# A change to a kernel

A Trainium2 kernel in Tile. Each change is traced through the code before it is run; then its result is given, and at the end why.

## The inputs

From the reference program:

~~~python
D_MODEL = 1024
BATCH = 1
SEQ = 2048
DEPTH = 1
N_MEM = 256
CONV_WIDTH = D_MODEL // 2
CONV_KERNEL = 31
RET_WIDTH = D_MODEL - CONV_WIDTH
RET_HEADS = 4
RET_HEAD_DIM = RET_WIDTH // RET_HEADS
RET_CHUNK = 128
ROPE_BASE = 10000.0
IN_COLS = 2 * CONV_WIDTH + 4 * RET_WIDTH
SPLITS = (CONV_WIDTH, 2 * CONV_WIDTH, 2 * CONV_WIDTH + RET_WIDTH,
          2 * CONV_WIDTH + 2 * RET_WIDTH, 2 * CONV_WIDTH + 3 * RET_WIDTH)
XATTN_HEADS = 4
XATTN_HEAD_DIM = D_MODEL // XATTN_HEADS
D_FF = 4 * D_MODEL
LN_EPS = 1e-5
DN_ALPHA = (2.0 * DEPTH) ** 0.25
DN_BETA = (8.0 * DEPTH) ** -0.25
kernel_name = "deepnorm_conformer_retention_hybrid"
_first_inputs = setup_inputs
_narrow_inputs = setup_inputs
~~~

The reference program's inputs, by name, type and shape:

~~~text
x: float32 [1, 2048, 1024]
mem: float32 [1, 256, 1024]
w_in: float32 [1, 1024, 3072]
conv_w: float32 [1, 31, 512]
conv_b: float32 [1, 512]
conv_ln_g: float32 [1, 512]
conv_ln_b: float32 [1, 512]
ret_gn_g: float32 [1, 512]
ret_gn_b: float32 [1, 512]
w_out: float32 [1, 1024, 1024]
ln1_g: float32 [1, 1024]
ln1_b: float32 [1, 1024]
w_xq: float32 [1, 1024, 1024]
w_xk: float32 [1, 1024, 1024]
w_xv: float32 [1, 1024, 1024]
w_xo: float32 [1, 1024, 1024]
ln2_g: float32 [1, 1024]
ln2_b: float32 [1, 1024]
w_up: float32 [1, 1024, 4096]
w_down: float32 [1, 4096, 1024]
ln3_g: float32 [1, 1024]
ln3_b: float32 [1, 1024]
~~~

## The kernel

This version passes the check below. Parts that the changes do not touch are left out, as marked.

~~~python
import math
from contextlib import ExitStack
import numpy as np
import concourse.bass as bass
import concourse.tile as tile
from concourse import mybir
from concourse.masks import make_identity
from concourse._compat import with_exitstack
F32 = mybir.dt.float32
F32R = mybir.dt.float32r
AF = mybir.ActivationFunctionType
ALU = mybir.AluOpType
PSUM = bass.MemoryType.PSUM
P = 128
D = 1024
S = 2048
KT = D // P
# ... lines 18 to 23 left out
NMEM = 256
XH = 4
# ... lines 26 to 31 left out
BUFS = {"V": 3, "W": 1, "X": 16, "Ya": 10, "Yb": 6, "Z": 8, "R": 4, "B": 2, "Ha": 2, "Hb": 3, "Hc": 3}
@with_exitstack
def hybrid_layer(ctx: ExitStack, tc: tile.TileContext, a: dict, out: bass.AP):
    nc = tc.nc
    sp = nc.sync
    ordered = {"pe": False, "rest": False}
    def follow(ins, other):
        tc.add_manual_dep(ins.ins, other.ins.name,
                          mybir.DependencyInfo(mybir.DependencyClass.NoSync, mybir.DependencyReason.DATA),
                          reason="order as written")
    class Engine:
        def __init__(self, eng, kind):
            self.eng, self.kind, self.last = eng, kind, None
        def __getattr__(self, name):
            fn = getattr(self.eng, name)
            def op(*args, **kw):
                ins = fn(*args, **kw)
                if ordered[self.kind]:
                    if self.last is not None:
                        follow(ins, self.last)
                    self.last = ins
                return ins
            return op
    pe = Engine(nc.tensor, "pe")
    dve, act, pool = (Engine(e, "rest") for e in (nc.vector, nc.scalar, nc.gpsimd))
    scratch = ctx.enter_context(tc.tile_pool(name="scratch", bufs=1, space=bass.MemoryType.DRAM))
    cu_d = scratch.tile([4, P, S], F32, name="cu_d")
    rt_d = scratch.tile([4, P, S], F32, name="rt_d")
# ... lines 60 to 66 stand in the diff
    const = ctx.enter_context(tc.tile_pool(name="const", bufs=1))
    small = ctx.enter_context(tc.tile_pool(name="small", bufs=4))
    slots = ctx.enter_context(tc.tile_pool(name="slots", bufs=1))
    psum = ctx.enter_context(tc.tile_pool(name="psum", bufs=1, space=PSUM))
    def sb(tag, shape, name, dtype=F32):
        return slots.tile(shape, dtype, name=name, tag=tag, bufs=BUFS[tag])
    def pp(name, cols=512):
        return psum.tile([P, cols], F32, name=name, tag="p", bufs=3)
    def pt_(name):
        return psum.tile([P, 512], F32, name=name, tag="t", bufs=1)
    def psm(name, cols=512):
        return psum.tile([P, cols], F32, name=name, tag="s", bufs=2)
    def pw(name):
        return psum.tile([P, 512], F32, name=name, tag="w", bufs=2)
    last_load = [None]
    def load(dst, src):
        i = sp.dma_start(dst, src)
        if last_load[0] is not None:
            follow(i, last_load[0])
        last_load[0] = i
        return i
    ident = const.tile([P, P], F32, name="ident")
    make_identity(nc, ident)
# ... lines 90 to 94 left out
        pe.matmul(ps, lhsT=lhsT, rhs=rhs, start=start, stop=stop, **kw)
    def transpose(dst, src):
        pe.transpose(dst, src, ident)
# ... lines 98 to 101 left out
    def run(units, hooks):
        hooks = sorted(hooks, key=lambda q: q[0])
        for i, unit in enumerate(units):
            while hooks and hooks[0][0] <= i:
                hooks.pop(0)[1]()
            unit()
        for _, fn in hooks:
            fn()
    def lo_pool(lo, raw, hi):
        shape = raw.shape
        if len(shape) == 2 and shape[1] > 512:
            for o in range(0, shape[1], 512):
                lo_pool(lo[:, o:o + 512], raw[:, o:o + 512], hi[:, o:o + 512])
        elif len(shape) == 3 and shape[1] * shape[2] > 512:
            for o in range(0, shape[1], shape[1] // 2):
                q = slice(o, o + shape[1] // 2)
                pool.tensor_tensor(lo[:, q, :], raw[:, q, :], hi[:, q, :].bitcast(F32), op=ALU.subtract)
        else:
            pool.tensor_tensor(lo, raw, hi.bitcast(F32), op=ALU.subtract)
    def lo_dve(lo, raw, hi):
        dve.tensor_tensor(lo, raw, hi.bitcast(F32), op=ALU.subtract)
    def half_stats(src, st, i):
        if st is None:
            st = small.tile([P, 2, 6], F32, name="st", tag="st")
        dve.bn_stats(st[:, i, :], src[:, i * 512:(i + 1) * 512])
        return st
    def mean_rstd(src, width, st=None):
        n = width // 512
        if st is None:
            for i in range(n):
                st = half_stats(src, st, i)
# ... lines 133 to 140 left out
    def norm_late(z, st=None):
        mv, rs = mean_rstd(z, D, st)
# ... lines 143 to 145 left out
    def affine(z, g, b, dst, cut=512):
        for eng, sl in ((dve, slice(0, cut)), (pool, slice(cut, 1024)))[:1 if cut == D else 2]:
            eng.tensor_tensor(z[:, sl], z[:, sl], g[:, sl], op=ALU.mult)
            eng.tensor_tensor(z[:, sl], z[:, sl], b[:, sl], op=ALU.add)
        return sp.dma_start(dst, z)
    def layer_norm(z, g, b, dst):
        norm(z)
        return affine(z, g, b, dst)
    def layer_norm_last(z, g, b, dst, st):
        mv, rs = mean_rstd(z, D, st)
# ... lines 156 to 161 left out
        for q in (slice(0, 352), slice(352, 704)):
            dve.scalar_tensor_tensor(z[:, q], z[:, q], mv[:, 0:1], g[:, q], op0=ALU.subtract, op1=ALU.mult)
            dve.scalar_tensor_tensor(z[:, q], z[:, q], rs, b[:, q], op0=ALU.mult, op1=ALU.add)
            sp.dma_start(dst[:, q], z[:, q])
# ... lines 166 to 174 left out
    def load_consts():
        load(convw, a["conv_w"])
        load(convb, a["conv_b"])
        load(mask, a["mask"])
        load(vsc, a["vsc"])
        load(epsn, a["epsn"])
        load(gng, a["ret_gn_g"])
        load(gnb, a["ret_gn_b"])
# ... lines 183 to 187 left out
    def pump(n):
        for _ in range(n):
# ... lines 190 to 193 left out
            q.pop(0)()
# ... lines 195 to 198 left out
    def queue_conv(h, c, tb, u):
# ... lines 200 to 208 left out
        def last():
            tap(TAPS - 1)
            ev = sb("Z", [P, 512], "cev")
            act.copy(ev, state["acc"])
            t0 = h * T + o
            sp.dma_start(cu_d[c, :, t0:t0 + 512], ev)
        pending.append([first] + [lambda k=k: tap(k) for k in range(1, TAPS - 1)] + [last])
    feed = []
    fed = [0, 0]
    def raw_ahead(upto):
        while fed[0] < min(upto, len(feed)):
            feed[fed[0]].append(feed[fed[0]][0]())
            fed[0] += 1
    def split_next():
        raw_ahead(fed[1] + 4)
        _, split, raw = feed[fed[1]]
        fed[1] += 1
        split(raw)
    def feed_x(h, tb, k):
        def go():
            raw = sb("R", [P, 2, 512], "xraw")
            t0 = h * T + tb * 512
            load(raw, a["xT"][:, k:k + 2, t0:t0 + 512])
            return raw
        def split(raw):
            hi = sb("X", [P, 2, 512], "xhi", F32R)
            lo = sb("X", [P, 2, 512], "xlo", F32R)
            act.copy(hi, raw)
            (lo_pool if h else lo_dve)(lo, raw, hi)
            xall.setdefault((h, tb), []).append((hi, lo))
        feed.append([go, split])
    def feed_w(i, k):
        def go():
            raw = sb("R", [P, 2, 384], "wraw")
            _, c, part = groups[i]
            load(raw, a["w_in"][c + 4 * part][:, k:k + 2, :])
            return raw
        def split(raw):
            hi = sb("Ya" if k < 6 else "Yb", [P, 2, 384], "whi", F32R)
            lo = sb("Ya" if k < 4 else "Yb", [P, 2, 384], "wlo", F32R)
            act.copy(hi, raw)
            lo_pool(lo, raw, hi)
            wq.setdefault(i, []).append((hi, lo))
        feed.append([go, split])
    def feed_out(k):
        def go():
            raw = sb("R", [P, D], "worw")
            load(raw, a["w_out"][k])
            return raw
        def split(raw):
            hi = sb("X", [P, D], "wohi", F32R)
            lo = sb("X", [P, D], "wolo", F32R)
            act.copy(hi, raw)
            (lo_dve if k < 4 and k % 2 else lo_pool)(lo, raw, hi)
            wout[k] = (hi, lo)
        feed.append([go, split])
    cd = [(1.0 - 2.0 ** (-5 - i)) ** P for i in range(HEADS)]
    states = sb("Z", [P, 2, HEADS, P], "states")
# ... lines 267 to 271 left out
    def head_tile(h, hd, tt, wg, sg, gn, extra):
# ... lines 273 to 277 left out
        ps = pp("pjh", 384)
        def unit(k):
            xh, xl = xt[k // 2]
            wh, wl = wg[k // 2]
            passes(ps, xh[:, k % 2, tk], xl[:, k % 2, tk], wh[:, k % 2, :], wl[:, k % 2, :], k == 0, k == KT - 1)
        run([lambda k=k: unit(k) for k in range(KT)], stages() + extra + taps(2 if (h, hd) == (NH - 1, 3) and tt > 3 else 4 if tt else 2, 8))
# ... lines 284 to 291 left out
        vt = aux[:, 2, :]
        act.activation(vt, ps[:, 256:384], AF.Copy, scale=vsc[:, hd:hd + 1])
# ... lines 294 to 296 left out
        new, old = states[:, gi % 2, hd, :], states[:, (gi + 1) % 2, hd, :]
        sT = aux[:, 3, :]
        j = tt % 4
        if j == 0:
            gn["yr"] = sb("B", [P, 2, 512], "yr")
# ... lines 302 to 305 left out
        def s1():
# ... lines 307 to 309 left out
            act.copy(qkT, pt[:, 0:256])
            psW = psm("psW", P)
            matmul(psW, qk[:, P:2 * P], vt, True, True)
            if gi == 0:
                act.copy(new, psW)
            else:
                dve.scalar_tensor_tensor(new, old, cd[hd], psW, op0=ALU.mult, op1=ALU.add)
        def s2():
            psS = psm("psS", P)
            matmul(psS, qkT[:, P:2 * P], qkT[:, 0:P], True, True)
            dve.scalar_tensor_tensor(sT, psS, 1.0 / cd[hd], mask, op0=ALU.mult, op1=ALU.mult)
            later.append((2, s3))
        def s3():
            psY = psm("psY", P)
            matmul(psY, sT, vt, True, gi == 0)
            if gi:
                matmul(psY, qkT[:, 0:P], old, False, True)
            act.copy(ysb[:, j * P:(j + 1) * P], psY)
# ... lines 328 to 332 left out
            pool.tensor_tensor(rs4, mv4[:, :, 1], epsn[:, hd:hd + 1].broadcast_to([P, 4]), op=ALU.add)
            pool.tensor_tensor(rs4, rs4, mhalf, op=ALU.pow)
            gn["rs"] = rs4
            later.append((1, s4))
        def s4():
            rs4 = gn["rs"]
            for i in range(4):
                y = ysb[:, i * P:(i + 1) * P]
                dve.tensor_scalar(y, y, mv4[:, i, 0:1], rs4[:, i:i + 1], op0=ALU.subtract, op1=ALU.mult)
            later.append((6, s5))
        def s5():
# ... lines 344 to 347 left out
            act.activation(r, pyt, AF.Identity, scale=gng[:, hd:hd + 1], bias=gnb[:, hd:hd + 1])
# ... lines 349 to 351 left out
            sp.dma_start(rt_d[hd, :, t0:t0 + 512], r)
        later.append((4, s1))
        later.append((8, s2))
    NT = S // P
    wout = {}
    def bcast(tag, names, width):
        t = sb(tag, [P, len(names), width], "bc_" + names[0])
        for i, n in enumerate(names):
            load(t[:, i, :], a[n].partition_broadcast(P))
        return [t[:, i, :] for i in range(len(names))]
# ... lines 362 to 365 left out
    def load_b(tt):
        if tt % 2 == 0:
            t0 = tt * P
            for nm, src in (("c", cu_d), ("r", rt_d)):
                blk[nm, tt] = blk[nm, tt + 1] = sb("Ya", [P, 4, 256], nm + "blk")
                load(blk[nm, tt], src[:, :, t0:t0 + 256].rearrange("c p t -> p c t"))
        xr = sb("Z", [P, D], "xr")
        load(xr, a["x"][tt * P:(tt + 1) * P, :])
        ready[tt] = [xr]
    def prep_b(tt, bank):
        cblk = blk.pop(("c", tt))
# ... lines 377 to 381 left out
    def prep_b1(tt):
        xr, pt, mv, rs = ready[tt]
        rblk = blk.pop(("r", tt))
        clg, clb = clgb
        tk = slice((tt % 2) * P, (tt % 2 + 1) * P)
        hhi = sb("Yb", [P, KT, P], "hhi", F32R)
        hlo = sb("Yb", [P, KT, P], "hlo", F32R)
        z = sb("Ha", [P, CW], "z")
        dve.scalar_tensor_tensor(z, pt, mv[:, 0:1], clg, op0=ALU.subtract, op1=ALU.mult)
# ... lines 391 to 393 left out
        act.copy(hhi[:, 4:8, :], rblk[:, :, tk])
        lo_pool(hlo[:, 4:8, :], rblk[:, :, tk], hhi[:, 4:8, :])
# ... lines 396 to 398 left out
    def prep_b2(tt):
        xr, hhi, hlo, z, _ = ready[tt]
# ... lines 401 to 404 left out
        l2 = hlo[:, 0:4, :].rearrange("p c t -> p (c t)")
        act.mul(h2, pb, 0.5)
        dve.scalar_tensor_tensor(l2, pb, 0.5, h2.bitcast(F32), op0=ALU.mult, op1=ALU.subtract)
    def out_b(tt, hooks):
        xr, hhi, hlo = ready.pop(tt)[:3]
        ps = [pp("po") for _ in range(2)]
        def unit(n, i):
# ... lines 412 to 414 left out
            passes(ps[n], hhi[:, k, :], hlo[:, k, :], whi[:, sl], wlo[:, sl], i == 0, i == KT - 1)
            if i == KT - 1:
# ... lines 417 to 419 left out
        else:
            seq = [(n, i) for n in range(2) for i in range(KT)]
        run([lambda q=q: unit(*q) for q in seq], hooks)
        layer_norm(xr, l1g, l1b, x1_d[tt * P:(tt + 1) * P, :])
    def load_cln():
        clgb.extend(bcast("Ya", ["conv_ln_g", "conv_ln_b"], CW))
# ... lines 426 to 431 left out
    def load_mem():
        for k in range(0, KT, 4):
            raw = sb("R", [P, 4, NMEM], "mraw")
            load(raw, a["memT"][:, k:k + 4, :])
            hi = sb("Ya", [P, 4, NMEM], "mhi", F32R)
            lo = sb("Ya", [P, 4, NMEM], "mlo", F32R)
            act.copy(hi, raw)
            lo_pool(lo, raw, hi)
            mem.append((hi, lo))
    def load_c(w, i, dve_lo, tag="Yb"):
        raw = sb("R", [P, D], "craw")
        load(raw, a[w][i])
        hi = sb(tag, [P, D], "chi", F32R)
        lo = sb(tag, [P, D], "clo", F32R)
        act.copy(hi, raw)
        (lo_dve if dve_lo else lo_pool)(lo, raw, hi)
        return hi, lo
    KP = range(0, KT, 2)
# ... lines 450 to 462 left out
    for _ in range(2 * len(KP)):
# ... lines 464 to 466 left out
    for gi, (h, c, part) in enumerate(groups):
        wg = wq.pop(gi)
        if part == 0:
            u = sb("Z", [P, TAPS - 1 + T], "u")
# ... lines 471 to 474 left out
            sg = sb("Z", [P, T], "sg")
            for tb in range(2):
                ps = [pp("pj") for _ in range(3)]
                th = sb("Z", [P, 2, 512], "th")
                o = TAPS - 1 + tb * 512
                def proj(j, k):
# ... lines 481 to 483 left out
                    passes(ps[j], wh[:, k % 2, w], wl[:, k % 2, w], xh[:, k % 2, :], xl[:, k % 2, :],
                           k == 0, k == KT - 1)
                if gi == 0 and tb == 0:
                    seq = [(j, k) for k in range(KT) for j in (1, 0, 2)]
                else:
                    seq = [(j, k) for j in (1, 0, 2) for k in range(KT)]
# ... lines 490 to 503 left out
        else:
            gn = {}
            for tt in range(T // P):
                last = h == NH - 1 and c == 3
                hooks = tail_hooks(tt) if last else []
                if (tt < 4 and not last) or (tt >= 4 and c == 3):
                    hooks.append((2, split_next))
# ... lines 511 to 513 left out
    for tt in range(NT):
# ... lines 515 to 517 left out
        if tt == 0:
# ... lines 519 to 521 left out
            hooks += [(n, lambda: [fn() for _, fn in stages()]) for n in (9, 12, 15)]
            l1g, l1b = [bcast("B", [n], D)[0] for n in ("ln1_g", "ln1_b")]
# ... lines 524 to 528 left out
        if tt + 1 < NT:
            hooks.append((9, lambda tt=tt: prep_b2(tt + 1)))
# ... lines 531 to 534 left out
        if tt == NT - 4:
            load_mem()
            cw.append(load_c("w_xk", 0, False))
        if tt == NT - 2:
            cw.append(load_c("w_xk", 1, True, "Ya"))
            cw.append(load_c("w_xk", 2, False, "Ya"))
    ordered["pe"] = False
    kvT = {"k": [], "v": []}
    def project(nm, ct):
        tl = kvT[nm]
        if nm == "k" and ct < len(cw):
            hi, lo = cw[ct]
        else:
            hi, lo = load_c("w_x" + nm, ct, ct % 2)
        if ct % 4 == 0:
            tl.append((sb("Z", [P, 4, NMEM], "thi", F32R), sb("Z", [P, 4, NMEM], "tlo", F32R)))
        ps = pp("pc")
        for k in range(KT):
            mh, ml = mem[k // 4]
            c = slice(k * P, (k + 1) * P)
            passes(ps[:, :NMEM], hi[:, c], lo[:, c], mh[:, k % 4, :], ml[:, k % 4, :], k == 0, k == KT - 1)
        th, tlo = tl[-1][0][:, ct % 4, :], tl[-1][1][:, ct % 4, :]
        act.copy(th, ps[:, :NMEM])
        lo_dve(tlo, ps[:, :NMEM], th)
    XTAG = {1: "X", 2: "X", 6: "X", 7: "X", 5: "Ya", 3: "Ya", 4: "Yb"}
    def dtag(i, n):
        return XTAG[i] if i != 4 else ("Ya", "Yb")[n]
    qk_t = {}
    keep = {}
    ktag = {0: ["Ha", "Ha", "Hb", "Hb"], 1: ["Hb", "Hc", "Hc", "Hc"]}
    def fold_q(hd):
        wt = [load_c("w_xq", 2 * hd + i, i) for i in range(2)]
        n, o = hd // 2, slice((hd % 2) * NMEM, (hd % 2 + 1) * NMEM)
        for fp in range(KT // 2):
            ps = pp("pc").rearrange("p (f m) -> p f m", f=2)
            for f in range(2):
                fs = slice((2 * fp + f) * P, (2 * fp + f + 1) * P)
                for i in range(2):
                    k = 2 * hd + i
                    kh, kl = kvT["k"][k // 4]
# ... lines 575 to 586 stand in the diff
                split_q(1 if fp < 2 else 2, ps)
            elif fp < 2:
                t1 = keep[hd - 2, fp]
                b12 = keep[hd, fp] = sb("V", [P, 2, NMEM], "qkb")
                act.copy(b12, ps)
                dve.tensor_tensor(t1, ps, t1, op=ALU.subtract)
                split_q(5, t1)
            else:
                t1, b12, b21 = keep[hd - 2, fp - 2], keep[hd, fp - 2], keep[hd - 2, fp]
                t2 = sb("W", [P, 2, NMEM], "qkt")
# ... lines 597 to 611 stand in the diff
        raws = []
        for i in range(2):
            raw = sb("R", [P, D], "oraw")
            load(raw, a["w_xo"][2 * hd + i])
            raws.append(raw)
        for n in range(2):
            sl = slice(n * 512, (n + 1) * 512)
            wt = []
            for i in range(2):
                ta, tb_ = vh[n][i]
                hi = sb(ta, [P, 512], "ohi", F32R)
                lo = sb(tb_, [P, 512], "olo", F32R)
                act.copy(hi, raws[i][:, sl])
                (lo_dve if i else lo_pool)(lo, raws[i][:, sl], hi)
                wt.append((hi, lo))
            for mt in range(2):
                ps = pp("pc")
                for i in range(2):
                    k = 2 * hd + i
                    th, tl = kvT["v"][k // 4]
                    ms = slice(mt * P, (mt + 1) * P)
# ... lines 633 to 669 stand in the diff
    waiting = []
    def late(fn):
        flush()
        waiting.append(fn)
    def flush():
        while waiting:
            waiting.pop(0)()
    class Chain:
        pass
    def snapshot(ps):
        t = sb("Hb", [P, 512], "sn")
        act.copy(t, ps)
        return t
    normed = {}
    pair = {}
    def x2_turn(tt, g):
        xr = normed[tt]
        pt = (psm if g else pp)("xt")
        for c in range(4):
            o = (g * 4 + c) * P
            transpose(pt[:, c * P:(c + 1) * P], xr[:, o:o + P])
        if g:
            normed.pop(tt)
        h, j = tt // 8, tt % 8 // 2
        half = [slice(0, 512), slice(512, 1024)]
        def keep(i, t):
            sp.dma_start(xo_d[h][:, i - 1, :, j * P:(j + 1) * P], t.rearrange("p (k t) -> p k t", k=4))
        if g == 0:
            pair[tt % 2] = sb("V", [P, D], "xv")
        x0 = pair[0]
        if tt % 2 == 0:
            act.copy(x0[:, half[g]], pt)
# ... lines 702 to 704 left out
        if g == 0:
            ts = pair[2] = sb("V", [P, D], "xs")
            act.copy(x1[:, half[0]], pt)
            dve.tensor_tensor(ts[:, half[0]], pt, x0[:, half[0]], op=ALU.subtract)
            keep(5, ts[:, half[0]])
        else:
            ts = pair[2]
            act.copy(x1[:, half[1]], pt)
            keep(3, x1[:, half[1]])
            dve.tensor_tensor(ts[:, half[1]], pt, ts[:, half[0]], op=ALU.subtract)
            dve.tensor_tensor(x1[:, half[0]], pt, x1[:, half[0]], op=ALU.subtract)
            keep(6, ts[:, half[1]])
            keep(7, x1[:, half[0]])
            pool.tensor_tensor(x0[:, half[1]], x0[:, half[1]], ts[:, half[1]], op=ALU.subtract)
            keep(4, x0[:, half[1]])
    eload = load
# ... lines 721 to 725 left out
    def x_split(h, i, k):
        raw = raws.pop((h, i, k))
        hi = sb(XTAG[i], [P, 2, 512], "ehi", F32R)
        lo = sb(XTAG[i], [P, 2, 512], "elo", F32R)
        act.copy(hi, raw)
        late(lambda: lo_dve(lo, raw, hi))
        xo.setdefault((h, i), []).append((hi, lo))
# ... lines 733 to 735 left out
    def up_load(g):
        if g < UPS:
            a0, a1 = sb("R", [P, D], "ur0"), sb("R", [P, D], "ur1")
# ... lines 739 to 741 left out
    def up_make(g, i):
# ... lines 743 to 746 left out
        if i == 6:
            w[2] = sb("V" if g > 1 else "Yb", [P, D], "us")
            dve.tensor_tensor(w[2][:, c0], a1[:, c0], a1[:, c1], op=ALU.add)
            dve.tensor_tensor(w[2][:, c1], w[2][:, c0], a0[:, c0], op=ALU.subtract)
        elif i == 7:
            dve.tensor_tensor(a1[:, c0], a0[:, c0], a1[:, c0], op=ALU.subtract)
        elif i == 5:
            dve.tensor_tensor(a0[:, c1], a0[:, c1], w[2][:, c1], op=ALU.subtract)
        src = {1: a0[:, c0], 2: a0[:, c1], 3: a0[:, c1], 4: a1[:, c1]}.get(i)
        if src is None:
            src = {5: w[2][:, c0], 6: w[2][:, c1], 7: a1[:, c0]}[i]
        z = sb("B" if made[0] % 10 in (6, 7) else "Z", [P, 2, 512], "uo", F32R)
        made[0] += 1
        act.copy(z[:, 0, :], src)
        late(lambda: lo_dve(z[:, 1, :], src, z[:, 0, :]))
# ... lines 762 to 765 left out
    def dw_load(j):
        b0, b1 = sb("Ya", [P, D], "dr0"), sb("Ya", [P, D], "dr1")
        eload(b0, a["w_down"][2 * j])
        eload(b1, a["w_down"][2 * j + 1])
        draws[j] = b0, b1, sb("W", [P, 512], "ds")
    dn = [0]
    def dw_make(j, n):
        b0, b1, t2 = draws[j]
        i = (1, 5, 2, 6, 7, 4, 3)[n]
        if i == 5:
            dve.tensor_tensor(b0[:, c0], b0[:, c1], b0[:, c0], op=ALU.subtract)
        elif i == 6:
            dve.tensor_tensor(t2, b1[:, c1], b0[:, c0], op=ALU.subtract)
        elif i == 7:
            dve.tensor_tensor(b0[:, c1], b1[:, c1], b0[:, c1], op=ALU.subtract)
        elif i == 4:
            dve.tensor_tensor(b1[:, c0], b1[:, c0], t2, op=ALU.subtract)
        src = {1: b0[:, c0], 5: b0[:, c0], 2: b1[:, c0], 6: t2, 7: b0[:, c1], 4: b1[:, c0], 3: b1[:, c1]}[i]
        z = sb(("Yb", "Yb", "V")[dn[0] % 3], [P, 2, 512], "dw", F32R)
        dn[0] += 1
        act.copy(z[:, 0, :], src)
        def low():
            lo_dve(z[:, 1, :], src, z[:, 0, :])
            sp.dma_start(wdo_d[j][i - 1], z.bitcast(F32))
        late(low)
    def up_product(ps, c, i, start):
        w = wup.pop((c.g, i))
        x = xo[c.h, i]
        for k in range(4):
            hi, lo = x[k // 2]
            sl = slice(k * P, (k + 1) * P)
            passes(ps, w[:, 0, sl], w[:, 1, sl], hi[:, k % 2, :], lo[:, k % 2, :], start and k == 0, k == 3,
# ... lines 798 to 802 left out
    def up_all(at, ahead):
# ... lines 804 to 808 left out
        def squares(t, dst):
            def go():
                act.activation(t, t, AF.Relu)
                act.activation(t, t, AF.Square)
                sp.dma_start(dst, t)
            tail.append(go)
# ... lines 815 to 818 left out
        for n in range(7 * UPS + 7):
# ... lines 820 to 845 left out
            if last:
                if u == 0:
                    add(last, 1, 1, last.c, last.s3)
                elif u == 2:
# ... lines 850 to 852 left out
                    def go(t=t, dst=dst, ps=quarters(last.a)):
                        dve.scalar_tensor_tensor(t, ps, 0.0, t, op0=ALU.max, op1=ALU.mult)
                        sp.dma_start(dst, t)
                    tail.append(go)
# ... lines 857 to 873 left out
    def w_load(f, i):
        tag = "X" if i in (2, 6, 7, 5) else "Ya" if i in (3, 4) or f % 4 < 2 else "V"
# ... lines 876 to 882 left out
    def h_load(k, tags):
# ... lines 884 to 887 left out
        for n, (f, tb) in enumerate(((0, 0), (0, 1), (1, 1), (1, 0))):
# ... lines 889 to 893 left out
    def h_sum(k, n):
# ... lines 895 to 897 left out
        elif n == 1:
            dve.tensor_tensor(s2, s1, raw[0, 0], op=ALU.subtract)
        elif n == 2:
            dve.tensor_tensor(raw[0, 1], raw[0, 0], raw[0, 1], op=ALU.subtract)
        else:
            return dve.tensor_tensor(s4, raw[1, 0], s2, op=ALU.subtract)
    def h_split(k, i):
        raw, (s1, s2, s4) = hraw[k]
        src = {1: raw[0, 0], 2: raw[1, 0], 3: s4, 4: raw[1, 1], 5: s1, 6: s2, 7: raw[0, 1]}[i]
        if k == 0:
            tag = "R" if i in (5, 3) else "Z"
        else:
            tag = "Yb" if hn[0] % 10 < 6 else "R"
            hn[0] += 1
        z = sb(tag, [P, 2, DEEP, P], "ho", F32R)
        act.copy(z[:, 0], src)
        late(lambda: lo_dve(z[:, 1], src, z[:, 0]))
# ... lines 915 to 917 left out
    def load_acc(h, q):
        for tt in (2 * q, 2 * q + 1):
            z = sb("V" if (h, tt) == (1, 4) else "Z", [P, D], "acc")
            eload(z, x2_d[h * T + tt * P:h * T + (tt + 1) * P, :])
            acc[h, tt] = z
    def down_product(c, ps, i, start):
        z = hops.pop((c.k, i))
# ... lines 925 to 928 left out
        wdn.pop((c.k, i))
# ... lines 930 to 938 left out
    class Norm:
        def __init__(self, z, g, b, dst):
            self.z, self.g, self.b, self.dst = z, g, b, dst
        def stats(self):
            self.mv, self.rs = mean_rstd(self.z, D)
        def finish(self):
            z = self.z
            dve.scalar_tensor_tensor(z, z, self.mv[:, 0:1], self.g, op0=ALU.subtract, op1=ALU.mult)
            dve.scalar_tensor_tensor(z, z, self.rs, self.b, op0=ALU.mult, op1=ALU.add)
            sp.dma_start(self.dst, z)
# ... lines 949 to 952 left out
    def down_all():
        last = None
        carry = []
        for k in range(DOWN):
# ... lines 957 to 960 left out
            for u, fn in carry:
                todo[u].append(fn)
            carry = []
            for h, tt, u in NORMS.get(k, ()):
                t0 = h * T + tt * P
                o = Norm(acc[h, tt], l3[0], l3[1], out[t0:t0 + P, :])
                todo[u].append(o.stats)
                todo[u + 1].append(o.finish)
            if nx is not None:
                todo[5].append(lambda nx=nx: (h_sum(nx, 0), h_split(nx, 1), h_sum(nx, 1), h_split(nx, 2)))
                todo[6].append(lambda nx=nx: (h_sum(nx, 2), h_split(nx, 6), h_sum(nx, 3), h_split(nx, 7)))
                carry.append((0, lambda nx=nx: (h_split(nx, 5), h_split(nx, 3))))
                carry.append((1, lambda nx=nx: h_split(nx, 4)))
            def after(u, i):
# ... lines 975 to 984 left out
                if k == 2 and u == 0:
                    l3.extend(bcast("B", [n], D)[0] for n in ("ln3_g", "ln3_b"))
# ... lines 987 to 1009 left out
            down_product(c, c.c, 7, True)
            add_to(c, 1, 1, c.c)
            after(5, 7)
            down_product(c, c.a, 5, False)
            add_to(c, 1, 1, c.a)
            after(6, 5)
            last = c
        down_product(last, last.c, 4, False)
        add_to(last, 1, 0, last.c)
        t0 = T + 7 * P
        o = Norm(acc[1, 7], l3[0], l3[1], out[t0:t0 + P, :])
        o.stats()
        z = acc[1, 6]
        st = half_stats(z, None, 0)
        o.finish()
        down_product(last, last.a, 3, False)
        add_to(last, 0, 1, last.a)
        t0 = T + 6 * P
        layer_norm_last(z, l3[0], l3[1], out[t0:t0 + P, :], half_stats(z, st, 1))
    PAIRS = NT // 2
    GROUPS = 2 * PAIRS
    rows = {}
    hop = {}
    lsum = {}
# ... lines 1034 to 1040 stand in the diff
                rows[G, r, g] = z[:, g * 512:(g + 1) * 512]
    def half_load(G, r, g):
# ... lines 1043 to 1054 stand in the diff
        if src is None:
            src = lsum[G, i]
        act.copy(z[:, 0, :], src)
        late(lambda: lo_dve(z[:, 1, :], src, z[:, 0, :]))
    def piece(G, n):
        r, g = ((0, 0), (1, 0), (1, 1), (0, 1))[n]
        src = rows.pop((G, r, g))
        flush()
        pt = (pw if n % 2 else pt_)("dt")
        for c in range(4):
            transpose(pt[:, c * P:(c + 1) * P], src[:, c * P:(c + 1) * P])
        if n == 0:
            r11 = lsum[G, 0] = sb("Ha", [P, 512], "l11")
            act.copy(r11, pt)
            make(G, 1, pt)
        elif n == 1:
            lsum[G, 7] = sb("Hc", [P, 512], "l7")
            dve.tensor_tensor(lsum[G, 7], lsum[G, 0], pt, op=ALU.subtract)
            lsum[G, 8] = sb("Ha", [P, 512], "l21")
            act.copy(lsum[G, 8], pt)
        elif n == 2:
            lsum[G, 5] = sb("Hc", [P, 512], "l5")
            dve.tensor_tensor(lsum[G, 5], lsum[G, 8], pt, op=ALU.add)
            make(G, 4, pt)
            lsum[G, 6] = sb("Hc", [P, 512], "l6")
            dve.tensor_tensor(lsum[G, 6], lsum[G, 5], lsum[G, 0], op=ALU.subtract)
        else:
            lsum[G, 3] = sb("W", [P, 512], "l3")
            dve.tensor_tensor(lsum[G, 3], pt, lsum[G, 6], op=ALU.subtract)
            make(G, 2, pt)
    def d_product(ps, c, i, start):
        z = hop.pop((c.G, i))
        for k in range(4):
            sl = slice(k * P, (k + 1) * P)
# ... lines 1089 to 1095 stand in the diff
            self.tt = tt
        def stats(self):
# ... lines 1098 to 1104 stand in the diff
            tt = 2 * (G % PAIRS) + r
            z = sb("Z", [P, D], "xr")
            load(z, x1_d[tt * P:(tt + 1) * P, :])
            xr[tt] = z
    def residual(c, r, n, ps, first):
        tt = 2 * (c.G % PAIRS) + r
        z = xr[tt][:, n * 512:(n + 1) * 512]
        if first:
            dve.scalar_tensor_tensor(z, z, ALPHA, ps, op0=ALU.mult, op1=ALU.add)
        else:
            dve.tensor_tensor(z, z, ps, op=ALU.add)
        normed[tt] = xr[tt]
    def soft(c, r, n, src, n0, put):
        pr = c.pr[r]
        mx = small.tile([P, 2], F32, name="mx", tag="mx")
        sm = small.tile([P, 2], F32, name="sm", tag="sm")
        dve.tensor_reduce(mx, src.rearrange("p (h m) -> p h m", h=2), op=ALU.max, axis=mybir.AxisListType.X)
        dve.tensor_scalar(mx, mx, -1.0 / 16.0, None, op0=ALU.mult)
        ms = [slice((2 * n + i) * NMEM, (2 * n + i + 1) * NMEM) for i in range(2)]
        def exps():
            for i in range(2):
                act.activation(pr[:, ms[i]], src[:, i * NMEM:(i + 1) * NMEM], AF.Exp, scale=1.0 / 16.0,
                               bias=mx[:, i:i + 1], accum_out=sm[:, i:i + 1])
        def scale():
# ... lines 1129 to 1132 left out
            if not c.left[r]:
                t0 = (2 * c.G + r) * P
                sp.dma_start(pr_d[t0:t0 + P, :], pr)
        put(n0 + 1, exps)
        put(n0 + 2, scale)
    def d_all(at):
        def put(n, fn):
            at.setdefault(n, []).append(fn)
        last = c = None
        for n in range(7 * GROUPS + 5):
            G, u = n // 7, n % 7
            first = at.pop(n, [])
# ... lines 1145 to 1150 left out
            one = c and G < PAIRS
            if c:
# ... lines 1153 to 1159 left out
                elif u == 1:
                    b = pw("db")
                    d_product(b, c, 2, True)
                    if one:
                        c.pr[0] = sb("Z", [P, D], "pr")
# ... lines 1165 to 1185 left out
            if last:
                old = last.G < PAIRS
                if u == 0 and old:
                    last.pr[1] = sb("Z", [P, D], "pr")
# ... lines 1190 to 1192 left out
                    d_product(last.a, last, 3, False)
                    if old:
                        soft(last, 0, 1, last.a, n, put)
                    else:
                        residual(last, 0, 1, last.a, True)
                elif u == 4:
                    d_product(last.c, last, 4, False)
                    if old:
                        dve.tensor_tensor(last.pr[1][:, :512], last.c, last.s2, op=ALU.add)
                        soft(last, 1, 0, last.pr[1][:, :512], n, put)
                    else:
                        residual(last, 1, 0, last.c, False)
            for fn in first:
                fn()
            for fn in at.pop(n, []):
                fn()
        for n in sorted(at):
            for fn in at[n]:
                fn()
    row_load(0)
    for n in range(4):
        piece(0, n)
    for i in (6, 7, 5, 3):
# ... lines 1216 to 1223 stand in the diff
    for G in range(GROUPS - 1):
        n0, X = 7 * G, G + 1
        for n in range(4):
            put(n0 + n, lambda X=X, n=n: piece(X, n))
        for n, i in ((4, 6), (5, 7), (6, 5), (7, 3)):
            put(n0 + n, lambda X=X, i=i: make(X, i))
        if X + 1 < PAIRS:
            put(n0 + 4, lambda X=X: row_load(X + 1))
        elif X + 1 == PAIRS:
            put(n0 + 4, lambda: row_load(PAIRS))
            put(n0 + 8, lambda: row_load(PAIRS + 1))
        elif X + 1 == PAIRS + 1:
            pass
        elif X + 1 < GROUPS:
            for n, q in enumerate(((0, 0), (1, 0), (1, 1))):
                put(n0 + 4 + n, lambda X=X, q=q: half_load(X + 1, *q))
# ... lines 1240 to 1247 stand in the diff
        put(n0 + 9, o[0].stats)
        put(n0 + 10, o[0].finish)
        put(n0 + 11, o[1].stats)
        put(n0 + 12, o[1].finish)
        if G < GROUPS - 2:
            for n, q in enumerate(((0, 0), (0, 1), (1, 0), (1, 1))):
                put(n0 + 14 + n, lambda tt=tt, q=q: x2_turn(tt + q[0], q[1]))
    parts = [(i, k) for i in TURN for k in (0, 2)]
    def part(n):
        return lambda: x_split(0, *parts[n])
    def part_load(n, tag):
        return lambda: x_load(0, *parts[n], tag)
    n0 = 7 * (GROUPS - 1)
    put(n0, part_load(0, "Z"), part_load(1, "R"))
    put(n0 + 3, part(0), part(1), lambda: up_load(0), part_load(2, "Z"))
    put(n0 + 4, part_load(3, "Z"), part_load(4, "Z"))
# ... lines 1264 to 1269 stand in the diff
    d_all(at)
    flush()
    at = {}
    put(0, n15.stats, part(7), part_load(9, "Z"))
    put(1, n15.finish, part(8))
    put(2, lambda: x2_turn(NT - 2, 0), part_load(10, "Z"))
    put(3, lambda: x2_turn(NT - 2, 1), lambda: up_load(1), part(9))
    put(4, lambda: x2_turn(NT - 1, 0), part_load(11, "Z"))
    put(5, lambda: x2_turn(NT - 1, 1), part(10))
    put(6, part(11), part_load(12, "Z"), part_load(13, "Z"))
    put(8, part(12))
    put(9, part(13))
    for start, end, jobs in ((14, 105, range(8)), (119, 203, range(8, 16))):
        for m, j in enumerate(jobs):
            n0 = start + (end - start) * m // 8
            put(n0 - 3, lambda j=j: dw_load(j))
            for q, o in enumerate((0, 1, 3, 4, 5, 6, 7)):
                put(n0 + o, lambda j=j, q=q: dw_make(j, q))
    b0 = 7 * (NF - 1)
    for i, n in ((1, 0), (2, 1), (6, 3), (7, 5), (5, 6), (3, 9), (4, 11)):
        for q, k in enumerate((0, 2)):
            tag = {0: "V", 1: "Ya", 2: "Yb"}[(2 * TURN.index(i) + q) // 2 % 3]
            put(b0 + max(n - 2, 0), lambda i=i, k=k, tag=tag: x_load(1, i, k, tag))
            put(b0 + n + 1 + q, lambda i=i, k=k: x_split(1, i, k))
    def first_hidden():
        h_load(0, ["R", "R", "Yb", "Yb", "B", "B", "W"])
    def sums():
        for n in range(4):
            last_sum.append(h_sum(0, n))
# ... lines 1299 to 1329 left out
_ORDER = ["x", "xT", "memT", "w_in", "conv_w", "conv_b", "conv_ln_g", "conv_ln_b", "ret_gn_g", "ret_gn_b",
          "w_out", "ln1_g", "ln1_b", "w_xq", "w_xk", "w_xv", "w_xo", "ln2_g", "ln2_b", "w_up", "w_down",
          "ln3_g", "ln3_b", "rope", "mask", "vsc", "epsn"]
def kernel(**inputs):
# ... lines 1334 to 1336 left out
    def tiles(w, cols):
        return w.reshape(KT, P, -1, cols).transpose(2, 1, 0, 3)
    w_in = v["w_in"][0].reshape(KT, P, 6, 4, P)
    groups = [w_in[:, :, [0, 1, 5], c] for c in range(4)] + [w_in[:, :, [2, 3, 4], c] for c in range(4)]
    lay = {
        "x": v["x"][0],
        "xT": v["x"][0].T.reshape(KT, P, S).transpose(1, 0, 2),
        "memT": v["mem"][0].T.reshape(KT, P, NMEM).transpose(1, 0, 2),
        "w_in": np.stack([g.transpose(1, 0, 2, 3).reshape(P, KT, 384) for g in groups]),
# ... lines 1346 to 1349 left out
        "w_out": v["w_out"][0].reshape(KT, P, D),
        "w_xq": v["w_xq"][0].T.reshape(KT, P, D),
        "w_xk": tiles(v["w_xk"][0], P).reshape(KT, P, D),
        "w_xv": tiles(v["w_xv"][0], P).reshape(KT, P, D),
        "w_xo": v["w_xo"][0].reshape(KT, P, D),
        "w_up": tiles(v["w_up"][0], P).reshape(FT, P, D),
        "w_down": v["w_down"][0].reshape(FT, P, D),
    }
    for n in ("conv_ln_g", "conv_ln_b", "ln1_g", "ln1_b", "ln2_g", "ln2_b", "ln3_g", "ln3_b"):
# ... lines 1359 to 1366 left out
    out = nc.dram_tensor("out_0_dram", (S, D), F32, kind="ExternalOutput").ap()
# ... lines 1368 to 1370 left out
    return r.results[0]["out_0_dram"].reshape(1, S, D)
~~~

## The check

Each version is built for the chip and then run in the instruction-level simulator with its race detector on. The run must end, and the outputs must be finite and agree with the reference within bounds. A version can fail by a data race, a semaphore race, a deadlock, NaN or inf, wrong values, a read of memory that it has not written, or a refusal by the build. The simulator fills memory that was never written with NaN and refuses most reads of bytes that still belong to an earlier tile. Tile gives a tile its slot at its first write; tiles of one tag take their slots in the order in which the code first writes them, while other ready work may be reordered; a deadlock over slots is found when the kernel is built. The race detector takes semaphore waits and drains, with what follows from them, as order. Queue order serves between TensorE's matmuls and transposes, except in the row-tile case below; on another engine it does not order a compute instruction's write after an earlier compute instruction's read, whatever the distance. It also counts as data races, when nothing orders them, two engines on one PSUM bank and 32-partition quadrant, reads included; two matmuls from different row tiles of one tiling mode into one bank and quadrant; and two Pool instructions in which different Q7 cores both read or both write the same 16 partitions, the cores being counted from each operand's start partition. A wait on an engine's compute instruction covers its earlier compute instructions. Most reads of SBUF or PSUM bytes last written under another tensor's name are refused, padding included.

## Change 1, to the kernel above

~~~diff
--- before.py
+++ after.py
@@ -60,7 +60,7 @@
     x1_d = scratch.tile([S, D], F32, name="x1_d")
     x2_d = scratch.tile([S, D], F32, name="x2_d")
     pr_d = scratch.tile([S, D], F32, name="pr_d")
-    vo_d = [[scratch.tile([P, 2, 512], F32, name=f"vo_d{k}_{i}") for i in range(7)] for k in range(4)]
+    vo_d = scratch.tile([P, 7, 4, 512], F32, name="vo_d")
     xo_d = [scratch.tile([P, 7, 4, 512], F32, name=f"xo_d{h}") for h in range(NH)]
     h_d = [scratch.tile([P, 4, 2, 2, NF, P], F32, name=f"h_d{h}") for h in range(NH)]
     wdo_d = [[scratch.tile([P, 2, 512], F32, name=f"wdo_d{f}_{i}") for i in range(7)] for f in range(FT // 2)]
@@ -575,12 +575,12 @@
                     passes(ps[:, f, :], wt[i][0][:, fs], wt[i][1][:, fs], kh[:, k % 4, :], kl[:, k % 4, :],
                            i == 0, i == 1)
             q = fp % 2
-            def split_q(i, src, q=q):
+            def split_q(i, src, q=q, lo=lo_dve):
                 if (i, q) not in qk_t:
                     qk_t[i, q] = [sb(dtag(i, q), [P, 2, 512], nm, F32R) for nm in ("qkh", "qkl")]
                 qh, ql = qk_t[i, q]
                 act.copy(qh[:, :, o], src)
-                lo_dve(ql[:, :, o], src, qh[:, :, o])
+                lo(ql[:, :, o], src, qh[:, :, o])
             if n == 0:
                 raw = keep[hd, fp] = sb(ktag[hd][fp], [P, 2, NMEM], "qkr")
                 act.copy(raw, ps)
@@ -597,15 +597,17 @@
                 dve.tensor_tensor(t2, ps, t1, op=ALU.subtract)
                 dve.tensor_tensor(b12, ps, b12, op=ALU.subtract)
                 split_q(3, ps)
-                split_q(6, t2)
-                split_q(7, b12)
-                dve.tensor_tensor(b21, b21, t2, op=ALU.subtract)
+                split_q(6, t2, lo=lo_pool)
+                split_q(7, b12, lo=lo_pool)
+                pool.tensor_tensor(b21, b21, t2, op=ALU.subtract)
                 split_q(4, b21)
-    def split_v(k, i, src):
-        z = sb("Yb", [P, 2, 512], "vw", F32R)
-        act.copy(z[:, 0, :], src)
-        lo_dve(z[:, 1, :], src, z[:, 0, :])
-        sp.dma_start(vo_d[k][i - 1], z.bitcast(F32))
+    def keep_v(k, i, src):
+        sp.dma_start(vo_d[:, i - 1, k, :], src)
+    def copy_v(k, i, ps, tag="Yb"):
+        z = sb(tag, [P, 512], "vw")
+        act.copy(z, ps)
+        keep_v(k, i, z)
+        return z
     vh = [[("Ha", "Ha"), ("Hb", "Hc")], [("Hb", "Hb"), ("Hc", "Hc")]]
     vkeep = {}
     def fold_v(hd):
@@ -633,37 +635,30 @@
                     passes(ps, th[:, k % 4, ms], tl[:, k % 4, ms], wt[i][0], wt[i][1], i == 0, i == 1)
                 k = (2 * hd + mt) % 4
                 if hd < 2 and n == 0:
-                    vkeep[k] = sb("Z", [P, 2, 512], "vk")
-                    act.copy(vkeep[k][:, 0, :], ps)
-                    split_v(k, 1, ps)
+                    vkeep[k, 1] = copy_v(k, 1, ps)
                 elif hd < 2:
-                    act.copy(vkeep[k][:, 1, :], ps)
-                    dve.tensor_tensor(vkeep[k][:, 0, :], ps, vkeep[k][:, 0, :], op=ALU.subtract)
-                    split_v(k, 5, vkeep[k][:, 0, :])
+                    z = vkeep[k] = sb("Z", [P, 2, 512], "vk")
+                    act.copy(z[:, 1, :], ps)
+                    dve.tensor_tensor(z[:, 0, :], ps, vkeep[k, 1], op=ALU.subtract)
+                    keep_v(k, 5, z[:, 0, :])
                 elif n == 0:
-                    vkeep[k, 2] = sb("V", [P, 512], "vk2")
-                    act.copy(vkeep[k, 2], ps)
-                    split_v(k, 2, ps)
+                    vkeep[k, 2] = copy_v(k, 2, ps, "V")
                 else:
-                    t2 = sb("W", [P, 512], "vt")
-                    dve.tensor_tensor(t2, ps, vkeep[k][:, 0, :], op=ALU.subtract)
-                    dve.tensor_tensor(vkeep[k][:, 1, :], ps, vkeep[k][:, 1, :], op=ALU.subtract)
-                    split_v(k, 3, ps)
-                    split_v(k, 6, t2)
-                    split_v(k, 7, vkeep[k][:, 1, :])
-                    dve.tensor_tensor(vkeep[k, 2], vkeep[k, 2], t2, op=ALU.subtract)
-                    split_v(k, 4, vkeep[k, 2])
-    for nm, fold in (("k", fold_q), ("v", fold_v)):
-        for hd in range(XH):
-            if nm == "k" or hd:
-                project(nm, 2 * hd)
-                project(nm, 2 * hd + 1)
-            if hd:
-                fold(hd - 1)
-        if nm == "k":
-            project("v", 0)
-            project("v", 1)
-        fold(XH - 1)
+                    z, t2, t4 = vkeep[k], sb("Yb", [P, 512], "vt"), sb("Yb", [P, 512], "vt")
+                    copy_v(k, 3, ps)
+                    dve.tensor_tensor(t2, ps, z[:, 0, :], op=ALU.subtract)
+                    dve.tensor_tensor(z[:, 1, :], ps, z[:, 1, :], op=ALU.subtract)
+                    pool.tensor_tensor(t4, vkeep[k, 2], t2, op=ALU.subtract)
+                    keep_v(k, 6, t2)
+                    keep_v(k, 7, z[:, 1, :])
+                    keep_v(k, 4, t4)
+    for nm in ("k", "v"):
+        for ct in range(KT):
+            project(nm, ct)
+        for hd in ((0, 1) if nm == "k" else (2, 3)):
+            fold_q(hd)
+    for hd in range(XH):
+        fold_v(hd)
     TURN = [1, 2, 6, 7, 5, 3, 4]
     UPS = NH * NF
     c0, c1 = slice(0, 512), slice(512, 1024)
@@ -1034,7 +1029,7 @@
     vop = {}
     def row_load(G):
         for r in range(2):
-            z = sb("Z", [P, D], "xd")
+            z = sb("Z" if G else "B", [P, D], "xd")
             t0 = (2 * (G % PAIRS) + r) * P
             load(z, (x1_d if G < PAIRS else pr_d)[t0:t0 + P, :])
             for g in range(2):
@@ -1043,12 +1038,17 @@
         z = rows[G, r, g] = sb("Hb", [P, 512], "ph")
         t0 = (2 * (G % PAIRS) + r) * P
         load(z, pr_d[t0:t0 + P, g * 512:(g + 1) * 512])
-    def v_load(i):
-        vop[i] = []
-        for k in range(4):
-            z = sb(dtag(i, k // 2), [P, 2, 512], "vw", F32R)
-            load(z.bitcast(F32), vo_d[k][i - 1])
-            vop[i].append((z[:, 0, :], z[:, 1, :]))
+    vraw = {}
+    def v_load(i, k):
+        vraw[i, k] = sb("V", [P, 2, 512], "vr")
+        load(vraw[i, k], vo_d[:, i - 1, k:k + 2, :])
+    def v_split(i, k):
+        src = vraw.pop((i, k))
+        hi = sb(dtag(i, k // 2), [P, 2, 512], "vh", F32R)
+        lo = sb(dtag(i, k // 2), [P, 2, 512], "vl", F32R)
+        act.copy(hi, src)
+        late(lambda: lo_dve(lo, src, hi))
+        vop[i, k] = hi, lo
     def make(G, i, src=None):
         tag = "R" if i in (1, 2, 6, 7) else "Yb" if i != 4 or G % 2 else "V" if G < PAIRS else "Z"
         z = hop[G, i] = sb(tag, [P, 2, 512], "dm", F32R)
@@ -1089,7 +1089,7 @@
             if c.G < PAIRS:
                 h, l = (t[:, k % 2, :] for t in qk_t[i, k // 2])
             else:
-                h, l = vop[i][k]
+                h, l = (t[:, k % 2, :] for t in vop[i, k - k % 2])
             passes(ps, z[:, 0, sl], z[:, 1, sl], h, l, start and k == 0, k == 3, skip_group_check=True)
     class Norm2:
         def __init__(self, tt):
@@ -1098,7 +1098,7 @@
             self.late = norm_late(normed[self.tt])
         def finish(self):
             self.late()
-            affine(normed[self.tt], l2g, l2b, x2_d[self.tt * P:(self.tt + 1) * P, :], 256)
+            affine(normed[self.tt], l2[0], l2[1], x2_d[self.tt * P:(self.tt + 1) * P, :], 256)
     xr = {}
     def xr_load(G):
         for r in range(2):
@@ -1216,8 +1216,8 @@
         make(0, i)
     flush()
     row_load(1)
-    l2g, l2b = [bcast("B", [n], D)[0] for n in ("ln2_g", "ln2_b")]
     ordered["pe"] = ordered["rest"] = True
+    l2 = []
     at = {}
     def put(n, *fns):
         at.setdefault(n, []).extend(fns)
@@ -1240,8 +1240,13 @@
             put(n0 + 8, lambda X=X: half_load(X + 1, 0, 1))
         if X >= PAIRS:
             put(n0 + 4, lambda X=X: xr_load(X))
-    for n, i in ((0, 1), (1, 2), (3, 6), (5, 7), (6, 5), (9, 3), (11, 4)):
-        put(7 * (PAIRS - 1) + n, lambda i=i: v_load(i))
+    vparts = [(i, k) for i in TURN for k in (0, 2)]
+    for m, n in enumerate((1, 2, 3, 3, 4, 5, 6, 7, 8, 9, 11, 12, 14, 15)):
+        put(7 * (PAIRS - 1) + n, lambda m=m: v_split(*vparts[m]))
+        if m < 2:
+            put(7 * (PAIRS - 1) - 2, lambda m=m: v_load(*vparts[m]))
+        if m + 2 < 14:
+            put(7 * (PAIRS - 1) + n, lambda m=m: v_load(*vparts[m + 2]))
     for G in range(PAIRS, GROUPS - 1):
         n0, tt = 7 * G, 2 * (G - PAIRS)
         o = [Norm2(tt), Norm2(tt + 1)]
@@ -1264,6 +1269,7 @@
     put(n0 + 5, part(2), part_load(5, "Z"))
     put(n0 + 6, part(3), part(4), lambda: x2_turn(NT - 4, 0), part_load(6, "R"))
     put(n0 + 9, part(5), lambda: x2_turn(NT - 4, 1), lambda: up_make(0, 1), part_load(7, "R"), part_load(8, "Z"))
+    put(14, lambda: l2.extend(bcast("B", [n], D)[0] for n in ("ln2_g", "ln2_b")))
     n14, n15 = Norm2(NT - 2), Norm2(NT - 1)
     put(n0 + 10, n14.stats)
     put(n0 + 11, lambda: up_make(0, 2), lambda: x2_turn(NT - 3, 0), part(6), lambda: x2_turn(NT - 3, 1), n14.finish)
~~~

### Trace

1. Hunks in order.
 - `vo_d` becomes one DRAM tile [P, 7, 4, 512].
 - `split_q` gains `lo=`, and for 6 and 7 the subtract goes to Pool, as does `b21 - t2`.
 - `split_v` becomes `keep_v`/`copy_v`, storing plain F32.
 - `fold_v` keeps P11 in Yb, "vk" in Z, and t2 in Yb instead of W, with t4 in Yb too.
 - The order of `project` and the folds changes.
 - `row_load(0)` uses tag B.
 - `v_load`/`v_split` go through three V slots, and `late` runs the low part.
 - `d_product` indexes `vop[i, k - k%2]`.
 - `l2` is filled at put(14), and the v puts run on 14 half-parts.

2. Pool operands. `split_q(6, t2, lo=lo_pool)`: t2 is W and b12 is V, so both are SBUF. `split_q(3, ps)` keeps `lo_dve`, and `pool.tensor_tensor(b21, b21, t2)` and the `t4` subtract read SBUF only. The Trainium skill's PSUM page bars GpSimd from PSUM, and none of these touches it. `lo_pool` on [P,2,256] has 512 elements, not above 512, so it is one instruction. All operands start at partition 0, so each core keeps its own 16 partitions.

3. New order, tag Z (8 slots). `project("k", 0..7)` takes 4 (ct 0 and ct 4). `fold_q(0)`, `fold_q(1)` read `kvT["k"][0]` only (k = 0..3). `project("v", 0..7)` takes 4 more: 8 at most, which fits. The "vk" tiles come at `fold_v(0)` and `fold_v(1)`, n = 1, four in all. By then both k pairs end with `fold_q(3)`, so Z holds 4 v + 4 vk = 8. No Z tile is needed before those release: `row_load(0)` is in B.

4. Tag Ya (10 slots): do the split tiles 5, 3 and 4 collide with `mem`? They want 4+4+2 = 10, and `mem` holds 4. Their first writes are in `fold_q(2)`, now after `project("v", 7)`, the last reader of `mem`. The new order relieves this tag.

5. Tag Yb (6). `fold_q(2)` takes 4 for wt and 2 for split (4, q=1); `fold_q(3)` takes 4 beside those 2. `fold_v` has 4 left. At hd 0, `vkeep[0,1]` and `vkeep[1,1]` hold 2 until n = 1 subtracts. At hd 2, n = 1, each mt writes vw, t2, t4 in that order: three, then the next mt takes slots as their stores end. t4 needs `vkeep[k,2]` in V, already written at n = 0. No tile waits on a later one of the tag. V: vkeep[0,2], vkeep[1,2], then two at hd 3 in 3 slots; the first two end with t4.

6. Values. P11 is in `vkeep[k,1]`, P12 in z[:,1], and z[:,0] = P12 − P11 stored as 5. Later t2 = P22 − z0 (6), z1 = P22 − P12 (7), t4 = P21 − t2 (4), and P22 is 3. These are the old formulas. Indices i = 1,5,2,3,6,7,4 for k = 0..3 are all stored, so every `vo_d[:, i-1, k:k+2, :]` read has been written under the same tile name. z[:,1] is written before its n = 1 read at hd ≥ 2, and the store of 5 reads z[:,0], which is not overwritten.

7. Split placement: is a qk tile still being read when its slot is wanted? With PAIRS = 8 the base is 49. Splits run at 50, 51 (i=1); 52, 52 (2); 53, 54 (6); 55, 56 (7); 57, 58 (5); 60, 61 (3); 63, 64 (4). The old loads sat at 49, 50, 52, 54, 55, 58, 60, so every split is later than the load that replaced the same slots. Printed product 4 of G = 7 runs at 56+4 = 60, before 63.

8. Other side: are the new operands traced before G = 8 reads them? Product 2 is at 57, with (2,2) split at 52; product 4 is at 67, with (4,2) split at 64. Some product lines are left out; shifting the old load times by 7 gives 56, 57, 59, 61, 62, 65, 67 for 1, 2, 6, 7, 5, 3, 4, and the second halves are at 51, 52, 54, 56, 58, 61, 64. The last low part is pended by `late`; `piece(10, 2)` at 65 begins with `flush()`, so it is written before 67. For (7,2) at 56 the flush is `piece(9,1)` at 57.

9. V slots (3) in this stretch: does `v_load(m+2)`, traced before the pended `lo_dve` of m, deadlock? The G = 6 product-4 hop is in V from 37 until 53. Loads 0 and 1 at 47 fill the rest. At 50: `v_split(0)` pends its low part, then load 2 wants vraw0's slot. The low part comes with `flush()` in `piece(8, 2)` at 51. Between the two there is the body of step 51, whose operands come from hops and rows loaded earlier; no load chained behind load 2 is needed. At 52: split 2, load 4, split 3; `late` in split 3 flushes the low part of 2, and split 3 needs load 3, which is chained before load 4 and waits on the low part of 1, flushed by `piece(8, 3)` earlier in the same list. At 53, `make(8, 6)` flushes the low part of 3 ahead of `xr_load`. After 53 a third slot is free. `x2_turn` first takes V at 70, after the last low part at 65. No cycle is found.

10. Yb at 64: live are product 3 of G = 8 (read at most at 65) and 4, 5, 3 of G = 9, four at most; with (4,2)'s two that is 6. It fits, and no first write there waits on a later one.

11. Tag B: `row_load(0)` takes both slots after the ln1 rows; `piece(0, n)` consumes them before step 14, where `l2.extend` loads two tiles. The first printed reader is `finish` at 56+10 = 66, so `l2[0]` and `l2[1]` exist. `up_make` in B comes at its seventh tile, and its Norm2 neighbours are as before.

12. Operand shape: `vop[i, k - k % 2]` with t[:, k % 2, :] gives [P,512], keyed by k = 0, 2 as `vparts` makes them. The list of 14 times matches 7 × 2 parts. hi comes from `act.copy` into F32R, lo from DVE into F32R, as in `x_split`.

13. Weighing: the riskiest new access is the V ring, where a load is traced ahead of the low part that frees its slot. The `flush()` opening `piece` and the one inside `late` close it, since nothing between needs a later load. No wrong index, unwritten read or illegal operand was found. The forecast is that it passes, with residual doubt over slot timing in lines left out.

Verdict before the run: it passes the check (chance of passing: 83 in 100).

### Result

The version passed the check.

## Why change 1 passed

A near version deadlocked:

~~~text
DeadlockException: Deadlock detected!
Tile vr_10279 (needed by I-10280, InstDMACopy from kernel.py::83) is waiting for a slot of tag 'V' of pool 'slots' (bufs=3); all of that tag's slots are held by vr_10273, vr_10275, vr_10277.
If the tiles on a line above must be live at the same time, raise bufs= for their tag or give some of them another tag.
  line 1372, in kernel: with tile.TileContext(nc) as tc:
~~~

From that version to this one:

~~~diff
--- before.py
+++ after.py
@@ -1244,6 +1244,8 @@
     for m, n in enumerate((1, 2, 3, 3, 4, 5, 6, 7, 8, 9, 11, 12, 14, 15)):
         put(7 * (PAIRS - 1) + n, lambda m=m: v_split(*vparts[m]))
-        put(7 * (PAIRS - 1) + (n if m > 2 else -3), *([lambda m=m: v_load(*vparts[m])] if m < 3 else []),
-            *([lambda m=m: v_load(*vparts[m + 3])] if m + 3 < 14 else []))
+        if m < 2:
+            put(7 * (PAIRS - 1) - 2, lambda m=m: v_load(*vparts[m]))
+        if m + 2 < 14:
+            put(7 * (PAIRS - 1) + n, lambda m=m: v_load(*vparts[m + 2]))
     for G in range(PAIRS, GROUPS - 1):
         n0, tt = 7 * G, 2 * (G - PAIRS)
~~~

The tightest place is tag V, `"V": 3`, through which 14 raw halves pass. The product-4 tile of G = 6 also sits there, made at step 37 and read at 53. The passing lines trace two loads at 47. Each `v_load(*vparts[m + 2])` is put after `v_split(*vparts[m])` in the same step, so at most two raws stand ahead of the splits.

Load 2, traced at 50, waits for raw 0. Its low part comes at 51 by the `flush()` opening `piece(8, 2)`, and nothing between needs load 2. At 52, `piece(8, 3)` flushes the low part of raw 1, which frees the slot for load 3 before split 3 reads it.

The near version put loads 0, 3, 1, 4, 2, 5 all at step 46, four steps before the first split. Its message shows that shape: `vr_10279` waits while `vr_10273`, `vr_10275` and `vr_10277` hold all three slots. The ids run evenly, so likely all four are from that burst. Which of the six they are, and the last edge of the cycle, the message does not say. `load` chains every later load behind the blocked one.

The rule is in the message: a tile waits while all its tag's slots are held. The build found it, so nothing reached a chip.

The trace in hindsight. Step 9 decided it: it traced the V ring with its three slots, the hop tile held until 53, the loads at 47, 50 and 52, and the flushes at 51 and 52 that free them. The counts recompute: splits at 50, 51, 52, 52, 53 and on to 64, old loads shifted by 7 at 56 to 67, and six Yb slots at 64.

Step 8 leaned on left-out product lines and placed them by the old load times; step 7 used the same old times. The pass settles, for the build and the simulator, the doubt about slot timing in step 13.

To carry over. When loads are prefetched through a tag with few slots and a chained load queue, count the loads traced before the first instruction that frees a slot, with other tiles of that tag, and find the flush that frees each slot before anything needs a later load.
